# A change to a kernel

A Trainium2 kernel in raw Bass. Each change is traced through the code before it is run; then its result is given, and at the end why.

## The inputs

From the reference program:

~~~python
D_MODEL = 1024
BATCH = 1
SEQ = 128
DEPTH = 1
DEC_BATCH = 1
DEC_SEQ = 512
PAST_LEN = 128
GRID_W = 64
POOL_WIDTH = 512
POOL_GROUPS = 4
POOL_GROUP_DIM = POOL_WIDTH // POOL_GROUPS
POOL_WINDOWS = (2, 4, 8, 16)
N_RET_HEADS = 4
RET_DK = 128
RET_DV = 256
RET_QK_WIDTH = N_RET_HEADS * RET_DK
RET_V_WIDTH = N_RET_HEADS * RET_DV
IN_WIDTH = POOL_WIDTH + 2 * RET_QK_WIDTH + 2 * RET_V_WIDTH
RET_CHUNK = 128
N_BRANCHES = 2
N_EXPERTS = 16
EXPERT_FF = 2816
EC_CAPACITY_FACTOR = 2
ROPE_BASE = 10000.0
EPS = 1e-6
kernel_name = "hybrid_pool_retention_ec_moe_diffusion_step"
_drawn_inputs = setup_inputs
def setup_inputs(seed: int = 0) -> dict:
    key = jax.random.key(seed)
    ks = jax.random.split(key, 26)
    f32 = jnp.float32
    nrm = lambda k, shape, s: jax.random.normal(k, shape, f32) * s
    gamma0 = 1.0 - 2.0 ** (-5.0 - np.arange(N_RET_HEADS, dtype=np.float32))
    decay_init = jnp.asarray(np.log(-np.log(gamma0)).astype(np.float32))
    return {
        "x_prompt": nrm(ks[0], (BATCH, SEQ, D_MODEL), 1.0),
        "x_sample": nrm(ks[1], (DEC_BATCH, DEC_SEQ, D_MODEL), 1.0),
        "c": nrm(ks[2], (DEC_BATCH, D_MODEL), 1.0),
        "state_ret": nrm(ks[3], (DEC_BATCH, DEPTH, 2, N_RET_HEADS, RET_DK, RET_DV), 1.0),
        "c_ctx": nrm(ks[4], (D_MODEL,), 1.0),
        "w_ada": nrm(ks[5], (DEPTH, D_MODEL, 6 * D_MODEL), 0.5 * D_MODEL ** -0.5),
        "b_ada": nrm(ks[6], (DEPTH, 6 * D_MODEL), 0.02),
        "norm1_g": 1.0 + nrm(ks[7], (DEPTH, D_MODEL), 0.02),
        "w_in": nrm(ks[8], (DEPTH, D_MODEL, IN_WIDTH), D_MODEL ** -0.5),
        "w_pool": nrm(ks[9], (DEPTH, POOL_GROUPS, POOL_GROUP_DIM, POOL_GROUP_DIM), POOL_GROUP_DIM ** -0.5),
        "pool_scale": 1.0 + nrm(ks[10], (DEPTH, POOL_WIDTH), 0.02),
        "w_pool_out": nrm(ks[11], (DEPTH, POOL_WIDTH, D_MODEL), POOL_WIDTH ** -0.5),
        "ret_decay": decay_init[None, None, :] + nrm(ks[12], (DEPTH, 2, N_RET_HEADS), 0.05),
        "ret_gn_g": 1.0 + nrm(ks[13], (DEPTH, RET_V_WIDTH), 0.02),
        "w_ret_out": nrm(ks[14], (DEPTH, RET_V_WIDTH, D_MODEL), RET_V_WIDTH ** -0.5),
        "w_branch_gate": nrm(ks[15], (DEPTH, D_MODEL, N_BRANCHES * D_MODEL), D_MODEL ** -0.5),
        "b_branch_gate": nrm(ks[16], (DEPTH, N_BRANCHES * D_MODEL), 0.02),
        "w_out": nrm(ks[17], (DEPTH, D_MODEL, D_MODEL), D_MODEL ** -0.5),
        "norm2_g": 1.0 + nrm(ks[18], (DEPTH, D_MODEL), 0.02),
        "w_router": nrm(ks[19], (DEPTH, D_MODEL, N_EXPERTS), D_MODEL ** -0.5),
        "w_exp_gate": nrm(ks[20], (DEPTH, N_EXPERTS, D_MODEL, EXPERT_FF), D_MODEL ** -0.5),
        "w_exp_up": nrm(ks[21], (DEPTH, N_EXPERTS, D_MODEL, EXPERT_FF), D_MODEL ** -0.5),
        "w_exp_down": nrm(ks[22], (DEPTH, N_EXPERTS, EXPERT_FF, D_MODEL), EXPERT_FF ** -0.5),
        "final_norm_g": 1.0 + nrm(ks[23], (D_MODEL,), 0.02),
    }
def setup_inputs(seed=0):
    import zlib
    import numpy as np
    out = dict(_drawn_inputs(seed))
    spreads = {}
    factors = {'pool_scale': 8.0,
     'ret_gn_g': 8.0,
     'b_branch_gate': 8.0,
     'norm2_g': 8.0,
     'final_norm_g': 2.907}
    for name, (base, spread) in spreads.items():
        noise = np.random.default_rng([zlib.crc32(name.encode()), seed]).standard_normal(out[name].shape)
        drawn = base * np.exp(spread * noise) if base else spread * noise
        out[name] = __import__('jax').numpy.asarray(drawn.astype(out[name].dtype))
    for name, factor in factors.items():
        out[name] = (out[name] * factor).astype(out[name].dtype)
    return out
~~~

## The kernel

This version passes the check below. Parts that the changes do not touch are left out, as marked.

~~~python
import numpy as np
import concourse.bass as bass
from concourse import mybir
from contextlib import ExitStack
F32 = mybir.dt.float32
F32R = mybir.dt.float32r
I32 = mybir.dt.int32
U32 = mybir.dt.uint32
ALU = mybir.AluOpType
ACT = mybir.ActivationFunctionType
AX = mybir.AxisListType
P = 128
D = 1024
KT = D // P
L_S, L_P = 512, 128
NS = L_S // P
NT = NS + 1
T = L_S + L_P
# ... lines 19 to 23 left out
DV = 256
NE = 16
FF = 2816
C_S, C_P = 2 * L_S // NE, 2 * L_P // NE
CAP = C_S + C_P
GRID_W = 64
EPS = 1e-6
WB = 2048
# ... lines 32 to 50 stand in the diff
    i = np.arange(P, dtype=np.float32)
    t = np.zeros((P, C_END), np.float32)
    t[:, C_ID:C_ID + P] = np.eye(P, dtype=np.float32)
# ... lines 54 to 63 left out
    row, col = (tok // GRID_W).astype(np.float32), (tok % GRID_W).astype(np.float32)
# ... lines 65 to 93 left out
        for lt in range(NT + 1):
# ... lines 95 to 113 left out
        for lt in range(NT):
# ... lines 115 to 125 left out
    for lt in range(NT):
# ... lines 127 to 132 left out
        self.at = {u: i for i, (u, _) in enumerate(units)}
# ... lines 134 to 152 left out
def build(nc, x_prompt, x_sample, c, state_ret, c_ctx, w_ada, b_ada, norm1_g, w_in, w_pool, pool_scale,
# ... lines 154 to 156 left out
    with ctx:
        base = 16512
        def at(name, offset, shape, dt=F32):
            return nc.alloc_sbuf_tensor_at(name, shape, dt, offset=base + offset)
        A, X, CC, RT, HT, M0 = 0, 45056, 65536, 116736, 141312, 174080
# ... lines 162 to 203 left out
        kpow = misc("kpow", [P, 2])
        edge = misc("edge", [P, 4, 16])
        mv = misc("mv", [P, NT, 2])
        small = misc("small", [P, 64])
        wr_sb = misc("wr_sb", [P, KT, NE])
        wp_sb = misc("wp_sb", [P, 4, P])
        dead = place[0]
# ... lines 211 to 220 left out
        assert base + place[0] <= 229344, place[0]
        pool_a = at("pool_a", dead, [P, 2, 544])
        gtmp = at("gtmp", dead + 4352, [P, 2, HALF])
        rtmp = at("rtmp", dead + 6912, [P, 2, HALF])
        g1_b = at("g1_b", dead + 9472, [P, 2, D])
        gs2_b = at("gs2_b", dead + 17664, [P, 2, D])
# ... lines 227 to 256 stand in the diff
        y_sq = at("y_sq", CC + 20480, [P, D])
        bank = [ctx.enter_context(nc.psum_tensor(f"bank{i}", [P, 512], F32)) for i in range(8)]
        ada_ps = bank[7]
        h2_dram = nc.dram_tensor("h2_scratch", (T, D), F32, kind="Internal").ap()
        acc_dram = nc.dram_tensor("acc_scratch", (T, D), F32, kind="Internal").ap()
        ada_dram = nc.dram_tensor("ada_scratch", (96, P), F32, kind="Internal").ap()
        def sem(name):
            return ctx.enter_context(nc.semaphore(name))
        s_x = [sem(f"s_x{i}") for i in range(NT)]
        s_cond, s_const, s_decay, s_s0 = sem("s_cond"), sem("s_const"), sem("s_decay"), [sem("s_s0a"), sem("s_s0b")]
        s_pow = sem("s_pow")
# ... lines 268 to 280 left out
        s_kdec, s_qdec = sem("s_kdec"), sem("s_qdec")
        s_state, s_outst, s_stdma = sem("s_state"), sem("s_outst"), sem("s_stdma")
        s_mv, s_osq, s_on = sem("s_mv"), sem("s_osq"), sem("s_on")
        s_adar, s_adaw, s_bc = sem("s_adar"), sem("s_adaw"), sem("s_bc")
        s_gsil, s_gmul, s_ghi, s_glo = sem("s_gsil"), sem("s_gmul"), sem("s_ghi"), sem("s_glo")
        acc_read["state"], acc_read["product"] = s_state, s_gmul
        s_pool, s_pooled = sem("s_pool"), sem("s_pooled")
        s_x2in = [sem(f"s_x2in{i}") for i in range(NT)]
        s_mixfree = sem("s_mixfree")
        dve_step, act_step = sem("dve_step"), sem("act_step")
        s_sh2, s_lg, s_lgt, s_lg_rows = sem("s_sh2"), sem("s_lg"), sem("s_lgt"), sem("s_lg_rows")
# ... lines 292 to 302 stand in the diff
            return x_sample[0, lt * P:(lt + 1) * P, :] if lt < NS else x_prompt[0]
        def w_source(b):
            kind, i = b
            col = {"ada": 0, "u": 0, "q": 512, "k": 1024, "v": 1536, "g": 2560, "sr": D, "ro": 0, "sp": 0, "wo": 0}
            mat = {"ada": w_ada, "sr": w_branch_gate, "sp": w_branch_gate, "ro": w_ret_out, "wo": w_out}
# ... lines 308 to 310 left out
            o = col[kind] + 256 * i
            return m[0, :, o:o + 256].rearrange("(k p) f -> p k f", p=P), 256
        def wait_raw_free(eng, n):
            before = n - RAW_T
            if 0 <= before < WHOLE:
# ... lines 316 to 325 stand in the diff
                                   b_branch_gate[0], b_ada[0])):
                n = v.shape[0] // P
                if first <= i < last:
                    eng.dma_start(vec_rows[row:row + n, :], v.rearrange("(k p) -> k p", p=P)).then_inc(s_cond, 16)
                row += n
            assert row == N_VEC
        @block.sync
        def _(sp):
            sp.dma_start(ident[:], tables[:, C_ID:C_ID + P]).then_inc(s_cond, 16)
            load_vectors(sp, 0, 4)
            for n, b in enumerate(BLOCKS):
                wait_raw_free(sp, n)
                src, width = w_source(b)
                sp.dma_start(raw_t[:, n % RAW_T, :].rearrange("p (k f) -> p k f", f=width), src)\
# ... lines 340 to 359 stand in the diff
            for lt in range(NT):
                sp.wait_ge(s_y, lt + 1)
                dst = y_sample[0, lt * P:(lt + 1) * P, :] if lt < NS else y_prompt[0]
                sp.dma_start(dst, y_tile[:, lt, :]).then_inc(s_out, 16)
            sp.wait_ge(s_out, 16 * NT)
            sp.wait_ge(s_stdma, 16 * 2 * H)
        @block.gpsimd
        def _(pool):
# ... lines 368 to 476 left out
            for y in range(24, 40):
                ct, f = divmod(y - 24, 2)
                pool.wait_ge(s_ghi, y + 1)
                nc.gpsimd.tensor_tensor(act_lo[:, ct, f * HALF:(f + 1) * HALF], rtmp[:, y % 2, :],
                                        act_hi[:, ct, f * HALF:(f + 1) * HALF].bitcast(F32), ALU.subtract).then_inc(s_glo, 1)
# ... lines 482 to 484 left out
            for lt in range(NT):
                pool.wait_ge(s_h2, lt + 1)
                pool.dma_start(acc_dram[lt * P:(lt + 1) * P, :], x2[:, lt, :]).then_inc(s_acc, 16)
                pool.dma_start(h2_dram[lt * P:(lt + 1) * P, :], h2[:, lt % 3, :]).then_inc(s_h2w[lt], 16)
            pool.wait_ge(s_acc, 16 * NT)
# ... lines 490 to 496 stand in the diff
                               ada_row(5, cnd).to_broadcast([n, 8, P])).then_inc(s_g2, 16)
            def hold():
                nc.gpsimd.tensor_tensor(small[:, 62:64], kpow[:], kpow[:], ALU.add).then_inc(s_hold, 1)
            def gather():
                pool.indirect_dma_start(x_rows[:], None, h2_dram, bass.IndirectOffsetOnAxis(idx_gather[:, 0:1], 0))\
                    .then_inc(e_gath, 16)
            def scatter():
                pool.indirect_dma_start(acc_dram, bass.IndirectOffsetOnAxis(idx_scatter[:, 0:1], 0), out_rows[:], None,
                                        compute_op=ALU.add).then_inc(s_acc, 16)
            pool.wait_ge(e_idx, 1)
            hold()
            gather()
# ... lines 509 to 520 stand in the diff
            with pool.Fori(0, NE - 1) as e:
                expert(e, False)
            expert(NE - 1, True)
        def qk_t(s, tr):
# ... lines 525 to 527 left out
            dst = (q_t if kind == "q" else k_t)[:, 2 * i:2 * i + 2, lt * P:(lt + 1) * P]
            nc.scalar.activation(dst, src[:, 0:256].rearrange("p (a b) -> p a b", a=2), ACT.Copy)\
# ... lines 530 to 537 left out
        def _(act):
# ... lines 539 to 651 left out
            for m in range(32, 52):
# ... lines 653 to 667 left out
                for cc in range(4 if kind == "po" else 2):
                    for f in range(2):
# ... lines 670 to 683 left out
                        elif kind in ("sr", "sp"):
# ... lines 685 to 688 left out
                            dst, b0 = (mix, 8) if kind == "sr" else (sig_p, 0)
                            nc.scalar.activation(dst[:, ct, span], src, ACT.Sigmoid, bias=bbg[:, b0 + ct:b0 + ct + 1])\
                              .then_inc(acc_read["act"], 1)
                        elif kind == "po":
# ... lines 693 to 695 left out
                            nc.scalar.activation(act_hi[:, ct, span], rtmp[:, z % 2, :], ACT.Copy).then_inc(s_ghi, 1)
            for m in range(52, 56):
                split(m + 1)
            for lt in range(NT):
                act.wait_ge(s_x2, 3 * NT + lt + 1)
# ... lines 701 to 710 stand in the diff
                        act.wait_ge(s_lg, lt - 1)
# ... lines 712 to 750 stand in the diff
            for lt in range(NT):
                act.wait_ge(s_fin[lt], 16)
                tick(nc.scalar.activation(y_sq[:], y_tile[:, lt, :], ACT.Square, accum_out=small[:, lt:lt + 1]))
            act.wait_ge(s_rstd, 2 + NT + 1)
            nc.scalar.activation(small[:, 16:21], small[:, 8:13], ACT.Sqrt).then_inc(s_sqrt, 1)
        @block.vector
        def _(dve):
            steps = [0]
            def tick(ins):
# ... lines 760 to 916 left out
            for m in range(32, 52):
# ... lines 918 to 932 left out
                for cc in range(4 if kind == "po" else 2):
                    for f in range(2):
# ... lines 935 to 954 left out
                        elif kind == "po":
# ... lines 956 to 962 left out
                            nc.vector.tensor_tensor(rtmp[:, z % 2, :], src, sig_p[:, ct, span], ALU.mult)\
                              .then_inc(acc_read["dve"], 1)
                            dve.wait_ge(acc_read["dve"], DVE_READ[kind, i, cc, f])
                            nc.vector.tensor_tensor(rtmp[:, z % 2, :], rtmp[:, z % 2, :], mix[:, ct, span], ALU.add)\
                              .then_inc(s_gmul, 1)
# ... lines 968 to 974 stand in the diff
                cs = slice(i * 256, (i + 1) * 256)
                src = acc(("wo", i, lt))[:, 0:256]
# ... lines 977 to 981 left out
                nc.vector.tensor_tensor(tmp, src, g1_b[:, cnd, cs], ALU.mult).then_inc(acc_read["dve"], 1)
# ... lines 983 to 988 left out
            def second_norm(lt):
# ... lines 990 to 999 left out
                nc.vector.tensor_tensor(h2[:, lt % 3, :], h2[:, lt % 3, :], sh2_b[cnd][:], ALU.add).then_inc(s_h2, 1)
# ... lines 1001 to 1006 left out
                    if i == 3 and lt >= 1:
                        mean_square(lt - 1)
# ... lines 1009 to 1024 stand in the diff
            tick(nc.vector.reduce_max(small[:, 48:48 + NT], aff[:], AX.X))
            nc.vector.tensor_tensor(aff[:], aff[:], small[:, 48:48 + NT].unsqueeze(2).to_broadcast([P, NT, NE]),
                                    ALU.subtract).then_inc(s_rmax, 1)
            dve.wait_ge(s_rexp, 1)
            tick(nc.vector.reduce_sum(small[:, 48:48 + NT], aff[:], AX.X))
            tick(nc.vector.reciprocal(small[:, 40:40 + NT], small[:, 48:48 + NT]))
            nc.vector.tensor_tensor(aff[:], aff[:], small[:, 40:40 + NT].unsqueeze(2).to_broadcast([P, NT, NE]),
                                    ALU.mult).then_inc(s_aff, 1)
            dve.wait_ge(tr_read["act"], TR_READ_AF)
            for lo, n, cap, c0 in ((0, L_S, C_S, 0), (L_S, L_P, C_P, C_S)):
                src = 0
                for r in range(cap // 8):
# ... lines 1037 to 1040 left out
                    if r + 1 < cap // 8:
                        tick(nc.vector.match_replace(out=aff_t[:, 1 - src, lo:lo + n], in_to_replace=top_v[:, o],
                                                     in_values=cur, imm_value=-1.0))
                        src = 1 - src
            dve.wait_ge(s_top, CAP // 8)
            tick(nc.vector.tensor_copy(top_f[:], top_i[:]))
            nc.vector.tensor_scalar(top_f[:, C_S:CAP], top_f[:, C_S:CAP], float(L_S), None, ALU.add).then_inc(s_top, 1)
            src = tr(("ix", 0, 0))
            nc.vector.tensor_copy(idx_all[:], src[0:CAP, 0:NE]).then_inc(s_idx, 1)
            dve.wait_ge(s_idx, 1)
            nc.vector.tensor_copy(idx_gather[:], idx_all[:, 0:1]).then_inc(e_idx, 1)
# ... lines 1052 to 1104 stand in the diff
            dve.wait_ge(s_fg, 16)
            dve.wait_ge(act_step, 2 * NT)
            nc.vector.tensor_scalar(small[:, 8:13], small[:, 0:NT], 1.0 / D, EPS, ALU.mult, ALU.add).then_inc(s_rstd, 1)
            dve.wait_ge(s_sqrt, 1 + NT + 1)
            tick(nc.vector.reciprocal(small[:, 24:29], small[:, 16:21]))
            for lt in range(NT):
                nc.vector.scalar_tensor_tensor(out=y_tile[:, lt, :], in0=y_tile[:, lt, :], scalar=small[:, 24 + lt:25 + lt],
                                               in1=fg_b[:], op0=ALU.mult, op1=ALU.mult).then_inc(s_y, 1)
        @block.tensor
        def _(pe):
            mm = nc.tensor.matmul
# ... lines 1116 to 1125 left out
            def transpose(dst, src):
                n = src.shape[0]
                return nc.tensor.transpose(dst, src, ident[0:n, 0:n])
            def ada(b):
                n = INDEX["ada", b]
                pe.wait_ge(w_lo_done, n - WHOLE + 1)
                wh = wt_hi[:, n % SPLIT_T, :].rearrange("p (k f) -> p k f", k=KT)
                wl = wt_lo[:, n % SPLIT_T, :].rearrange("p (k f) -> p k f", k=KT)
                pairs = [pr for k in range(KT) for pr in ((sc_hi[:, :, k], wh[:, k, :]), (sc_lo[:, :, k], wh[:, k, :]),
# ... lines 1135 to 1138 left out
            def ada_channels(b):
                pe.wait_ge(acc_read["act"], ACT_READ["ada", b, 0])
                for j in range(2):
                    c0 = 2 * (2 * b + j)
                    ins = transpose(ada_ps[:, c0:c0 + 2], ada_row_sb[b >= 8][:, b % 2, j * P:(j + 1) * P])
                if b in (7, 23):
                    ins.then_inc(ada_done, 1)
            def three(out, pairs, count):
                i = 0
                for a, b in pairs:
                    ins = mm(out, a, b, start=i == 0, stop=i == count - 1)
                    i += 1
                return ins
            def by_tokens(b, hi, lo, after=None):
# ... lines 1153 to 1156 left out
                for lt in range(NT):
# ... lines 1158 to 1163 left out
                    pairs = [pr for k in range(KT) for pr in ((hi[:, k, sl], wh[:, k, :]), (lo[:, k, sl], wh[:, k, :]),
# ... lines 1165 to 1169 left out
            def by_channels(b, hi, lo, kts, width):
                m = INDEX[b]
                pe.wait_ge(w_lo_done, m - WHOLE + 1)
                wh = wt_hi[:, m % SPLIT_T, :].rearrange("p (k f) -> p k f", k=kts)
                wl = wt_lo[:, m % SPLIT_T, :].rearrange("p (k f) -> p k f", k=kts)
                for cc in range(width // P):
                    cs = slice(cc * P, (cc + 1) * P)
                    for f in range(2):
                        o = acc(b + (cc, f))[:, 0:HALF]
                        fs = slice(f * HALF, (f + 1) * HALF)
                        pairs = [pr for k in range(kts) for pr in (
# ... lines 1181 to 1185 left out
            for b in range(WHOLE):
# ... lines 1187 to 1189 left out
                for k in range(KT):
                    ins = mm(o, scond[:, :, k], w[:, k, :], start=k == 0, stop=k == KT - 1)
                ins.then_inc(acc_full, 1)
# ... lines 1193 to 1195 left out
            def h_transpose(lt):
                pe.wait_ge(s_xn, lt + 1)
                for i in range(2):
                    o = tr(("h", lt, i))
# ... lines 1200 to 1205 stand in the diff
                kind, i = QKV[s // NT]
                lt = s % NT
                pe.wait_ge(s_rope, s + 1)
                o = tr(("t", kind, i, lt))
                for a in range(2):
                    src = q_rope[:, s % 2, a * P:(a + 1) * P] if kind == "q" else k_n[:, lt, i * 256 + a * P:i * 256 + (a + 1) * P]
                    ins = transpose(o[:, a * P:(a + 1) * P], src)
                ins.then_inc(tr_full, 1)
# ... lines 1214 to 1222 left out
            def on_transpose(h):
                for lt in range(NT):
                    pe.wait_ge(s_on, NT * h + lt + 1)
                    o = tr(("on", h, lt))
                    for a in range(2):
                        ins = transpose(o[:, a * P:(a + 1) * P], o_raw[:, lt, a * P:(a + 1) * P])
# ... lines 1229 to 1233 left out
            for h in range(H):
# ... lines 1235 to 1242 left out
                for lt in range(NT + 1):
# ... lines 1244 to 1246 left out
                    if lt:
# ... lines 1248 to 1251 left out
                        if t < NS:
                            mm(o, qf[:, t, :], s0[:, h % 2, 0, :] if t == 0 else states[:, t - 1, :], start=False, stop=False)
                            ins = mm(o, qb[:, t, :], s0[:, h % 2, 1, :] if t == 3 else states[:, 3 + 2 - t, :],
# ... lines 1255 to 1262 left out
            for m in range(32, 52):
# ... lines 1264 to 1276 left out
                hi, lo = {"ro": (ret_hi, ret_lo), "po": (py_hi, py_lo)}.get(kind, (act_hi, act_lo))
# ... lines 1278 to 1285 left out
            def h2_transpose(lt):
                pe.wait_ge(s_h2, lt + 1)
                for i in range(2):
                    o = tr(("h2", lt, i))
                    for a in range(4):
# ... lines 1291 to 1297 stand in the diff
            pe.wait_ge(s_const, 16 * N_CONST)
            for lt in range(NT):
                if lt + 1 < NT:
                    h2_transpose(lt + 1)
                pe.wait_ge(tr_read["act"], TR_READ_H2[lt])
                for k in range(KT):
                    ins = mm(bank[lt][0:NE, 0:P], wr_sb[:, k, :], h2_t[:, lt % 2, k * P:(k + 1) * P],
                             start=k == 0, stop=k == KT - 1)
                ins.then_inc(s_lg, 1)
            pe.wait_ge(s_lgt, NT)
            for lt in range(NT):
                ins = transpose(bank[7][:, lt * NE:(lt + 1) * NE], lg_t[:, lt * P:(lt + 1) * P])
            ins.then_inc(s_lg, 1)
            pe.wait_ge(s_aff, 1)
            for i, tiles in ((0, range(NS)), (1, (NS,))):
                o = tr(("af", i, 0))
                for lt in tiles:
                    ins = transpose(o[0:NE, (lt % NS) * P:(lt % NS + 1) * P], aff[:, lt, :])
                ins.then_inc(tr_full, 1)
# ... lines 1317 to 1377 stand in the diff
    out, n = {}, 0
    for u, e in units:
# ... lines 1380 to 1416 left out
~~~

## The check

Each version is built for the chip and then run in the instruction-level simulator with its race detector on. The run must end, and the outputs must be finite and agree with the reference within bounds. A version can fail by a data race, a semaphore race, a deadlock, NaN or inf, wrong values, a read of memory that it has not written, or a refusal by the build. The simulator fills memory that was never written with NaN and refuses most reads of bytes that still belong to an earlier tile.

## Change 1, to the kernel above

~~~diff
--- before.py
+++ after.py
@@ -32,19 +32,12 @@
 RAW_T = 3
 SPLIT_T = 2
 WHOLE = 8
-FB = 352
-NJ = FF // FB
-DQ = 256
-NQ = D // DQ
 FT = FF // P
-FTH = FT // 2
-EB = KT * FB
-assert EB == FTH * DQ
-NB = 2 * NJ + 2 * NQ
-RAW_E = 6
-SPLIT_E = 3
-TILE_EDGE = (0, 2, 5, 8, 11)
-NG = NJ + 2
+GROUP = (0, 6, 12, 18, 22)
+NG = 4
+NB = 24
+SLOTS = 12
+DOWN_AT, DOWN_N = (0, 3, 6, 9), (3, 3, 3, 2)
 C_ID, C_DPL, C_DMI, C_QF, C_QB, C_KP, C_COS, C_SIN, C_EDGE, C_END = (
     0, 128, 256, 384, 512, 640, 642, 642 + 512, 642 + 1024, 642 + 1024 + 64)
 def shape_tables():
@@ -227,30 +220,31 @@
         adar = at("adar", dead + 25856, [96, P])
         assert dead + 25856 + 512 <= 229344 - base
         h2 = at("h2", RT, [P, 3, D])
-        h2_t = at("h2_t", RT + 16384, [P, 2, D])
         x2_sq = at("x2_sq", HT, [P, D])
-        sh2_b = [at("sh2_sample", A + 40960, [P, D]), at("sh2_prompt", dead, [P, D])]
-        lg_t = at("lg_t", HT + 29056, [NE, T])
-        aff = at("aff", HT + 28672, [P, NT, NE])
-        aff_t = at("aff_t", HT, [NE, 2, T])
-        top_v = at("top_v", HT + 5120, [NE, CAP])
-        top_i = at("top_i", HT + 5504, [NE, CAP], U32)
-        top_f = at("top_f", HT + 5888, [NE, CAP])
-        idx_all = at("idx_all", HT + 6272, [CAP, NE], I32)
-        gate_all = at("gate_all", HT + 6336, [CAP, NE])
-        raw_e = at("raw_e", CC, [P, RAW_E, EB])
-        we_hi = [at(f"we_hi{i}", o, [P, EB], F32R) for i, o in enumerate((A, A + 11264, HT + 12288))]
-        we_lo = [at(f"we_lo{i}", o, [P, EB], F32R) for i, o in enumerate((A + 22528, A + 33792, dead + 9472))]
-        xs_hi, xs_lo = at("xs_hi", X, [P, KT, CAP], F32R), at("xs_lo", X + 2560, [P, KT, CAP], F32R)
-        x_rows = at("x_rows", X + 5120, [CAP, D])
-        out_rows = at("out_rows", X + 9216, [CAP, D])
-        g2_rows = at("g2_rows", X + 13312, [CAP, D])
-        silu_g = at("silu_g", X + 17408, [CAP, 2, FB])
-        hid = at("hid", HT + 6400, [CAP, 4 * FB])
-        hd_hi, hd_lo = at("hd_hi", HT + 23552, [P, FT, CAP], F32R), at("hd_lo", dead, [P, FT, CAP], F32R)
-        gate_cur = at("gate_cur", HT + 12160, [CAP, 1])
-        idx_gather = at("idx_gather", HT + 12192, [CAP, 1], I32)
-        idx_scatter = at("idx_scatter", HT + 12224, [CAP, 1], I32)
+        sh2_b = [at("sh2_sample", dead + 26400, [P, D]), at("sh2_prompt", dead, [P, D])]
+        tail = HT + 14336
+        h2_t = at("h2_t", tail, [P, 2, D])
+        hid_t = at("hid_t", tail, [P, FT, CAP])
+        aff_t = at("aff_t", tail + 8192, [NE, 2, T])
+        top_v = at("top_v", tail + 13312, [NE, CAP])
+        top_i = at("top_i", tail + 13696, [NE, CAP], U32)
+        top_f = at("top_f", tail + 14080, [NE, CAP])
+        idx_all = at("idx_all", tail + 14464, [CAP, NE], I32)
+        gate_all = at("gate_all", tail + 14528, [CAP, NE])
+        gate_cur = at("gate_cur", tail + 14592, [CAP, 1])
+        idx_gather = at("idx_gather", tail + 14624, [CAP, 1], I32)
+        idx_scatter = at("idx_scatter", tail + 14656, [CAP, 1], I32)
+        lg_t = at("lg_t", tail + 14720, [NE, T])
+        aff = at("aff", tail + 17280, [P, NT, NE])
+        assert 17280 + NT * NE * 4 <= HT + 32768 - tail
+        ring = [at("ring0", CC, [P, 4 * FF]), at("ring1", A, [P, 4 * FF]), at("ring2", CC + 45056, [P, 4 * FF])]
+        assert CC + 45056 + 16 * FF == tail
+        x_rows = at("x_rows", X, [CAP, D])
+        out_rows = at("out_rows", X + 4096, [CAP, D])
+        g2_rows = at("g2_rows", X + 8192, [CAP, D])
+        silu_g = at("silu_g", X + 12288, [P, FT, CAP])
+        x_t = at("x_t", dead, [P, KT, CAP])
+        out_t = at("out_t", dead + 4352, [P, KT, CAP])
         fg_b = at("fg_b", dead + 26400, [P, D])
         assert dead + 26400 + 4096 <= 229344 - base, dead
         y_tile = at("y_tile", CC, [P, NT, D])
@@ -292,11 +286,13 @@
         s_h2, s_h2w, s_acc = sem("s_h2"), [sem(f"s_h2w{i}") for i in range(NT)], sem("s_acc")
         s_rmax, s_rexp, s_aff = sem("s_rmax"), sem("s_rexp"), sem("s_aff")
         s_top, s_idx = sem("s_top"), sem("s_idx")
-        e_landed = [sem(f"e_landed{i}") for i in range(RAW_E)]
-        e_hi, e_lo, e_used = sem("e_hi"), sem("e_lo"), sem("e_used")
-        e_silu, e_hid, e_tr, e_tr_hi, e_tr_split = (sem(n) for n in ("e_silu", "e_hid", "e_tr", "e_tr_hi", "e_tr_split"))
-        s_hold, s_h2_gone = sem("s_hold"), sem("s_h2_gone")
-        e_out, e_idx, e_gath, s_g2 = sem("e_out"), sem("e_idx"), sem("e_gath"), sem("s_g2")
+        e_landed = [sem(f"e_landed{i}") for i in range(SLOTS)]
+        e_used, e_gfull, e_ufull, e_dfull = sem("e_used"), sem("e_gfull"), sem("e_ufull"), sem("e_dfull")
+        e_silu, e_hid, e_xt, e_x = sem("e_silu"), sem("e_hid"), sem("e_xt"), sem("e_x")
+        e_free = [sem(f"e_free{i}") for i in range(3)]
+        e_osb = {"act": sem("e_osb_act"), "dve": sem("e_osb_dve")}
+        e_outt, e_out = sem("e_outt"), sem("e_out")
+        s_hold, e_idx, e_gath, s_g2 = sem("s_hold"), sem("e_idx"), sem("e_gath"), sem("s_g2")
         s_fin, s_y, s_out = [sem(f"s_fin{i}") for i in range(NT)], sem("s_y"), sem("s_out")
         block = ctx.enter_context(nc.Block())
         def x_dram(lt):
@@ -316,10 +312,12 @@
                 eng.wait_ge(acc_full, ACC.full(("ada", before, 0)))
             elif before >= WHOLE:
                 eng.wait_ge(w_lo_done, before - WHOLE + 1)
-        def e_block(n):
-            if n < 2 * NJ:
-                return (w_exp_gate, w_exp_up)[n % 2], n // 2
-            return w_exp_down, n - 2 * NJ
+        def slot(n):
+            z = n % SLOTS
+            return ring[z // 4][:, z % 4 * FF:(z % 4 + 1) * FF]
+        def down_slot(n):
+            i = n % 4
+            return ring[n % SLOTS // 4][:, DOWN_AT[i] * D:(DOWN_AT[i] + DOWN_N[i]) * D]
         def load_vectors(eng, first, last):
             row = 0
             for i, v in enumerate((c[0], c_ctx, norm1_g[0], norm2_g[0], ret_gn_g[0], pool_scale[0],
@@ -340,20 +338,19 @@
                   .then_inc(w_landed[n % RAW_T], 16)
             with sp.Fori(0, NE) as e:
                 for n in range(NB):
-                    sp.wait_ge(e_lo, e * NB + n + 1)
-                    if n == 4:
-                        sp.wait_ge(s_h2_gone, 1)
-                    m, j = e_block(n)
-                    slot = raw_e[:, n % RAW_E, :]
-                    if n < 2 * NJ:
-                        src = m[0, bass.ds(e, 1), :, j * FB:(j + 1) * FB].rearrange("a (k p) f -> p (a k) f", p=P)
-                        dst = slot.rearrange("p (k f) -> p k f", f=FB)
+                    if n < SLOTS and n % 4 == 0:
+                        sp.wait_ge(e_free[n // 4], 1)
+                    sp.wait_ge(e_used, e * NB + n + 1 + (1 if n >= 16 and n % 4 < 3 else 0))
+                    if n < 16:
+                        m, k = (w_exp_gate, w_exp_up)[n // KT], n % KT
+                        src = m[0, bass.ds(e, 1), k * P:(k + 1) * P, :].rearrange("a p f -> p (a f)")
+                        dst = slot(n)
                     else:
-                        q, part = j // 2, j % 2
-                        src = m[0, bass.ds(e, 1), part * FTH * P:(part + 1) * FTH * P, q * DQ:(q + 1) * DQ]\
+                        t = FT // 2 * ((n - 16) // 4) + DOWN_AT[n % 4]
+                        src = w_exp_down[0, bass.ds(e, 1), t * P:(t + DOWN_N[n % 4]) * P, :]\
                             .rearrange("a (k p) f -> p (a k) f", p=P)
-                        dst = slot.rearrange("p (k f) -> p k f", f=DQ)
-                    sp.dma_start(dst, src).then_inc(e_landed[n % RAW_E], 16)
+                        dst = down_slot(n).rearrange("p (k f) -> p k f", f=D)
+                    sp.dma_start(dst, src).then_inc(e_landed[n % SLOTS], 16)
             sp.wait_ge(s_acc, 16 * NT + 16 * NE)
             for lt in range(NT):
                 sp.dma_start(y_tile[:, lt, :], acc_dram[lt * P:(lt + 1) * P, :]).then_inc(s_fin[lt], 16)
@@ -490,7 +487,7 @@
             for lt in range(NT):
                 pool.wait_ge(s_h2w[lt], 16)
             pool.wait_ge(tr_full, TR.full(("h2", NT - 1, 1)))
-            nc.gpsimd.tensor_copy(small[:, 56:57], kpow[:, 0:1]).then_inc(s_h2_gone, 1)
+            nc.gpsimd.tensor_copy(small[:, 56:57], kpow[:, 0:1]).then_inc(e_free[2], 1)
             pool.dma_start(fg_b[:], final_norm_g.rearrange("(a n) -> a n", a=1).to_broadcast([P, D])).then_inc(s_fg, 16)
             for cnd, lo, n in ((0, 0, C_S), (1, C_S, C_P)):
                 pool.dma_start(g2_rows[lo:lo + n, :].rearrange("p (j q) -> p j q", j=8),
@@ -509,12 +506,12 @@
             def expert(e, last):
                 if not last:
                     pool.wait_ge(e_idx, 2 * e + 2)
-                    pool.wait_ge(e_tr, NG * e + NG)
+                    pool.wait_ge(e_xt, 2 * e + 2)
                     pool.wait_ge(s_hold, 2 * e + 1)
                     hold()
                     gather()
                 pool.wait_ge(e_idx, 2 * e + 3 if not last else 2 * e + 2)
-                pool.wait_ge(e_out, NQ * e + 2 * NQ)
+                pool.wait_ge(e_out, 2 * e + 2)
                 pool.wait_ge(s_hold, 2 * e + 2 if not last else 2 * e + 1)
                 hold()
                 scatter()
@@ -701,10 +698,6 @@
                 tick(nc.scalar.activation(x2_sq[:], x2[:, lt, :], ACT.Square, accum_out=small[:, lt:lt + 1]))
                 act.wait_ge(s_rstd, 3 + lt)
                 nc.scalar.activation(small[:, 16 + lt:17 + lt], small[:, 8 + lt:9 + lt], ACT.Sqrt).then_inc(s_sqrt, 1)
-            def e_split(e, n):
-                act.wait_ge(e_landed[n % RAW_E], (e * (NB // RAW_E) + n // RAW_E + 1) * 16)
-                act.wait_ge(e_used, e * NB + n + 1)
-                nc.scalar.activation(we_hi[n % SPLIT_E][:], raw_e[:, n % RAW_E, :], ACT.Copy).then_inc(e_hi, 1)
             for lt in range(NT):
                 for i in range(2):
                     if lt >= 2 and i == 0:
@@ -712,39 +705,31 @@
                     src = tr(("h2", lt, i))
                     nc.scalar.activation(h2_t[:, lt % 2, i * 512:(i + 1) * 512], src[:, :], ACT.Copy)\
                       .then_inc(tr_read["act"], 1)
-                if lt == 1 or lt == 2:
-                    e_split(0, lt - 1)
             act.wait_ge(s_rmax, 1)
             nc.scalar.activation(aff[:], aff[:], ACT.Exp).then_inc(s_rexp, 1)
             for i, n in ((0, L_S), (1, L_P)):
                 src = tr(("af", i, 0))
                 nc.scalar.activation(aff_t[:, 0, i * L_S:i * L_S + n], src[0:NE, 0:n], ACT.Copy).then_inc(tr_read["act"], 1)
-            def tr_hi(e, g):
-                act.wait_ge(e_tr, NG * (e + 1) + g + 1)
-                dst, n = (xs_hi, 4) if g >= NJ else (hd_hi, TILE_EDGE[g % 4 + 1] - TILE_EDGE[g % 4])
-                t0 = 4 * (g - NJ) if g >= NJ else FTH * (g // 4) + TILE_EDGE[g % 4]
-                nc.scalar.activation(dst[:, t0:t0 + n, :], bank[5 + g % 2][:, 0:n * CAP].rearrange("p (a b) -> p a b", a=n),
-                                     ACT.Copy).then_inc(e_tr_hi, 1 if not (isinstance(e, int) and e < 0 and g == NJ) else NJ + 1)
-            e_split(0, 2)
-            tr_hi(-1, NJ)
-            tr_hi(-1, NJ + 1)
-            act.wait_ge(s_idx, 2)
-            nc.scalar.activation(small[:, 61:62], small[:, 24:25], ACT.Copy).then_inc(e_silu, NJ)
+            def x_to_t(e):
+                for i in range(2):
+                    act.wait_ge(e_xt, 2 * e + i + 1)
+                    nc.scalar.activation(x_t[:, 4 * i:4 * i + 4, :],
+                                         bank[i][:, 0:4 * CAP].rearrange("p (a b) -> p a b", a=4), ACT.Copy).then_inc(e_x, 1)
+            x_to_t(0)
             def expert(e, last):
-                for n in range(NB):
-                    j = n // 2
-                    if n < 2 * NJ and n % 2 == 0:
-                        act.wait_ge(e_used, e * NB + n + 1 + SPLIT_E)
-                        act.wait_ge(e_hid, NJ * e + NJ + j - 1)
-                        nc.scalar.activation(silu_g[:, j % 2, :], bank[j % 2][0:CAP, 0:FB], ACT.Silu).then_inc(e_silu, 1)
-                    if n in TR_AFTER:
-                        g = TR_AFTER[n]
-                        if g < NJ or not last:
-                            tr_hi(e, g)
-                    if n + SPLIT_E < NB:
-                        e_split(e, n + SPLIT_E)
-                    elif not last:
-                        e_split(e + 1, n + SPLIT_E - NB)
+                for g in range(NG):
+                    n = GROUP[g + 1] - GROUP[g]
+                    if g < NG - 1:
+                        act.wait_ge(e_gfull, 3 * e + g + 1)
+                    else:
+                        act.wait_ge(e_used, SLOTS + NB * e + 8)
+                    nc.scalar.activation(silu_g[:, GROUP[g]:GROUP[g + 1], :],
+                                         bank[g][:, 0:n * CAP].rearrange("p (a b) -> p a b", a=n), ACT.Silu).then_inc(e_silu, 1)
+                if not last:
+                    x_to_t(e + 1)
+                act.wait_ge(e_used, SLOTS + NB * e + NB)
+                nc.scalar.activation(out_t[:, 4:8, :], bank[3][:, 0:4 * CAP].rearrange("p (a b) -> p a b", a=4), ACT.Copy)\
+                  .then_inc(e_osb["act"], 1)
             with act.Fori(0, NE - 1) as e:
                 expert(e, False)
             expert(NE - 1, True)
@@ -968,7 +953,7 @@
                             z += 1
             dve.wait_ge(s_glo, z)
             nc.vector.tensor_copy(small[:, 61:62], kpow[:, 0:1]).then_inc(s_mixfree, 1)
-            nc.vector.tensor_copy(small[:, 59:60], kpow[:, 0:1]).then_inc(e_lo, RAW_E)
+            nc.vector.tensor_copy(small[:, 59:60], kpow[:, 0:1]).then_inc(e_free[0], 1)
             dve.wait_ge(s_bc, 64)
             def residual(i, lt):
                 cnd = int(lt == NS)
@@ -1009,16 +994,10 @@
             mean_square(NT - 1)
             second_norm(NT - 2)
             second_norm(NT - 1)
-            def e_split(e, n):
-                dve.wait_ge(e_hi, e * NB + n + 1)
-                nc.vector.tensor_tensor(we_lo[n % SPLIT_E][:], raw_e[:, n % RAW_E, :],
-                                        we_hi[n % SPLIT_E][:].bitcast(F32), ALU.subtract).then_inc(e_lo, 1)
             dve.wait_ge(s_h2, NT)
             for lt in range(NT):
                 dve.wait_ge(s_lg, lt + 1)
                 nc.vector.tensor_copy(lg_t[:, lt * P:(lt + 1) * P], bank[lt][0:NE, 0:P]).then_inc(s_lgt, 1)
-                if lt == 1 or lt == 3:
-                    e_split(0, lt // 2)
             dve.wait_ge(s_lg, NT + 1)
             nc.vector.tensor_copy(aff[:], bank[7][:, 0:NT * NE].rearrange("p (a b) -> p a b", a=NT)).then_inc(s_lg_rows, 1)
             dve.wait_ge(s_lg_rows, 1)
@@ -1052,53 +1031,34 @@
             src = tr(("ga", 0, 0))
             nc.vector.tensor_copy(gate_all[:], src[0:CAP, 0:NE]).then_inc(s_idx, 1)
             dve.wait_ge(s_idx, 2)
-            def tr_lo(e, g, inc=1):
-                dve.wait_ge(e_tr_hi, NG * (e + 1) + g + 1)
-                hi, lo, n = (xs_hi, xs_lo, 4) if g >= NJ else (hd_hi, hd_lo, TILE_EDGE[g % 4 + 1] - TILE_EDGE[g % 4])
-                t0 = 4 * (g - NJ) if g >= NJ else FTH * (g // 4) + TILE_EDGE[g % 4]
-                nc.vector.tensor_tensor(lo[:, t0:t0 + n, :], bank[5 + g % 2][:, 0:n * CAP].rearrange("p (a b) -> p a b", a=n),
-                                        hi[:, t0:t0 + n, :].bitcast(F32), ALU.subtract).then_inc(e_tr_split, inc)
-            e_split(0, 2)
-            tr_lo(-1, NJ, NJ + 1)
-            tr_lo(-1, NJ + 1)
-            nc.vector.tensor_copy(small[:, 58:59], kpow[:, 0:1]).then_inc(e_hid, NJ)
-            nc.vector.tensor_copy(small[:, 57:58], kpow[:, 0:1]).then_inc(e_out, NQ)
             dve.wait_ge(s_g2, 32)
             def expert(e, last):
                 if not last:
                     dve.wait_ge(e_gath, 16 * e + 16)
                     nc.vector.tensor_copy(idx_gather[:], idx_all[:, bass.ds(e + 1, 1)]).then_inc(e_idx, 1)
-                for n in range(NB):
-                    j = n // 2
-                    if n < 2 * NJ and n % 2:
-                        dve.wait_ge(e_used, e * NB + n + 1 + SPLIT_E)
-                        dve.wait_ge(e_silu, NJ * e + NJ + j + 1)
-                        g = j - 3 - (j % 4 == 3)
-                        dve.wait_ge(e_tr, NG * e + (NG + g + 1 if g >= 0 else NJ + g + 1))
-                        nc.vector.tensor_tensor(hid[:, (j % 4) * FB:(j % 4 + 1) * FB], silu_g[:, j % 2, :],
-                                                bank[2 + j % 2][0:CAP, 0:FB], ALU.mult).then_inc(e_hid, 1)
-                    if n == 11:
-                        dve.wait_ge(s_acc, 16 * NT + 16 * e)
-                        col = slice(e, e + 1) if isinstance(e, int) else bass.ds(e, 1)
-                        nc.vector.tensor_copy(idx_scatter[:], idx_all[:, col]).then_inc(e_idx, 1)
-                        nc.vector.tensor_copy(gate_cur[:], gate_all[:, col]).then_inc(s_idx, 1)
-                    if n in TR_AFTER:
-                        g = TR_AFTER[n]
-                        if g < NJ or not last:
-                            tr_lo(e, g)
-                    if n >= 2 * NJ and n % 2:
-                        q = (n - 2 * NJ) // 2
-                        dve.wait_ge(e_used, e * NB + n + 1 + SPLIT_E)
-                        if q == 0:
-                            dve.wait_ge(s_idx, e + 3)
-                        nc.vector.scalar_tensor_tensor(
-                            out=out_rows[:, q * DQ:(q + 1) * DQ], in0=bank[DOWN_BANK[q % 2]][0:CAP, 0:DQ],
-                            scalar=gate_cur[:, 0:1], in1=g2_rows[:, q * DQ:(q + 1) * DQ],
-                            op0=ALU.mult, op1=ALU.mult).then_inc(e_out, 1)
-                    if n + SPLIT_E < NB:
-                        e_split(e, n + SPLIT_E)
-                    elif not last:
-                        e_split(e + 1, n + SPLIT_E - NB)
+                for g in range(NG):
+                    n = GROUP[g + 1] - GROUP[g]
+                    if g < NG - 1:
+                        dve.wait_ge(e_ufull, 3 * e + g + 1)
+                    else:
+                        dve.wait_ge(e_used, SLOTS + NB * e + 16)
+                    dve.wait_ge(e_silu, NG * e + g + 1)
+                    nc.vector.tensor_tensor(hid_t[:, GROUP[g]:GROUP[g + 1], :], silu_g[:, GROUP[g]:GROUP[g + 1], :],
+                                            bank[4 + g][:, 0:n * CAP].rearrange("p (a b) -> p a b", a=n), ALU.mult)\
+                      .then_inc(e_hid, 1)
+                dve.wait_ge(s_acc, 16 * NT + 16 * e)
+                col = slice(e, e + 1) if isinstance(e, int) else bass.ds(e, 1)
+                nc.vector.tensor_copy(idx_scatter[:], idx_all[:, col]).then_inc(e_idx, 1)
+                nc.vector.tensor_copy(gate_cur[:], gate_all[:, col]).then_inc(s_idx, 1)
+                dve.wait_ge(e_dfull, e + 1)
+                nc.vector.tensor_copy(out_t[:, 0:4, :], bank[2][:, 0:4 * CAP].rearrange("p (a b) -> p a b", a=4))\
+                  .then_inc(e_osb["dve"], 1)
+                dve.wait_ge(s_idx, e + 3)
+                for i in range(2):
+                    dve.wait_ge(e_outt, 2 * e + i + 1)
+                    nc.vector.scalar_tensor_tensor(
+                        out=out_rows[:, i * 512:(i + 1) * 512], in0=bank[6 + i][0:CAP, :], scalar=gate_cur[:, 0:1],
+                        in1=g2_rows[:, i * 512:(i + 1) * 512], op0=ALU.mult, op1=ALU.mult).then_inc(e_out, 1)
             with dve.Fori(0, NE - 1) as e:
                 expert(e, False)
             expert(NE - 1, True)
@@ -1200,6 +1160,8 @@
                     for a in range(4):
                         k = 4 * i + a
                         ins = transpose(o[:, a * P:(a + 1) * P], xn[:, lt % 2, k * P:(k + 1) * P])
+                        if lt == 0 and k == 0:
+                            ins.then_inc(e_used, SLOTS)
                     ins.then_inc(tr_full, 1)
             h_transpose(0)
             def qk_transpose(s):
@@ -1291,7 +1253,7 @@
                         k = 4 * i + a
                         ins = transpose(o[:, a * P:(a + 1) * P], h2[:, lt % 3, k * P:(k + 1) * P])
                         if k == 0 and lt == 0:
-                            ins.then_inc(e_used, SPLIT_E)
+                            ins.then_inc(e_free[1], 1)
                     ins.then_inc(tr_full, 1)
             h2_transpose(0)
             pe.wait_ge(acc_read["dve"], DVE_READ["wo", 3, NT - 1])
@@ -1317,61 +1279,72 @@
             pe.wait_ge(s_top, CAP // 8 + 1)
             transpose(tr(("ix", 0, 0))[0:CAP, 0:NE], top_f[:]).then_inc(tr_full, 1)
             transpose(tr(("ga", 0, 0))[0:CAP, 0:NE], top_v[:]).then_inc(tr_full, 1)
-            def group(e, g):
-                if g >= NJ:
-                    pe.wait_ge(e_gath, 16 * e + 32)
-                else:
-                    pe.wait_ge(e_hid, NJ * e + NJ + g + 1)
-                if not (isinstance(e, int) and e < 0):
-                    pe.wait_ge(e_tr_split, NG * e + NG + g - 1)
-                n = 4 if g >= NJ else TILE_EDGE[g % 4 + 1] - TILE_EDGE[g % 4]
-                for i in range(n):
-                    t = 4 * (g - NJ) + i if g >= NJ else TILE_EDGE[g % 4] + i
-                    src = (x_rows if g >= NJ else hid)[:, t * P:(t + 1) * P]
-                    ins = transpose(bank[5 + g % 2][:, i * CAP:(i + 1) * CAP], src)
-                ins.then_inc(e_tr, NJ + 1 if isinstance(e, int) and e < 0 and g == NJ else 1)
+            def x_transpose(e):
+                pe.wait_ge(e_gath, 16 * e + 16)
+                for i in range(2):
+                    for a in range(4):
+                        k = 4 * i + a
+                        ins = transpose(bank[i][:, a * CAP:(a + 1) * CAP], x_rows[:, k * P:(k + 1) * P])
+                    ins.then_inc(e_xt, 1)
+            def out_transpose():
+                for i in range(2):
+                    for a in range(4):
+                        ins = transpose(bank[6 + i][0:CAP, a * P:(a + 1) * P], out_t[:, 4 * i + a, :])
+                    ins.then_inc(e_outt, 1)
+            def landed(e, n):
+                pe.wait_ge(e_landed[n % SLOTS], 32 * e + 16 * (n // SLOTS) + 16)
+            def hidden(e, n, first):
+                k, up = n % KT, n // KT
+                landed(e, n)
+                w = slot(n)
+                for t in range(FT):
+                    g = t // 6
+                    if k == 0 and t == 12 and not first:
+                        if not up:
+                            pe.wait_ge(e_osb["act"], e)
+                            pe.wait_ge(e_osb["dve"], e)
+                        else:
+                            pe.wait_ge(e_out, 2 * e)
+                    o = bank[4 * up + g][:, (t - GROUP[g]) * CAP:(t - GROUP[g] + 1) * CAP]
+                    ins = mm(o, w[:, t * P:(t + 1) * P], x_t[:, k, :], start=k == 0 and t == GROUP[g], stop=k == KT - 1,
+                             skip_group_check=True)
+                    if k == KT - 1 and t + 1 == GROUP[g + 1] and g < NG - 1:
+                        ins.then_inc(e_ufull if up else e_gfull, 1)
+                ins.then_inc(e_used, 1)
+            def down(e, n):
+                landed(e, n)
+                w = down_slot(n).rearrange("p (k f) -> p k f", f=D)
+                for i in range(DOWN_N[n % 4]):
+                    t = FT // 2 * ((n - 16) // 4) + DOWN_AT[n % 4] + i
+                    if t in GROUP:
+                        pe.wait_ge(e_hid, NG * e + GROUP.index(t) + 1)
+                    for j in range(KT):
+                        o = bank[2 + j // 4][:, j % 4 * CAP:(j % 4 + 1) * CAP]
+                        ins = mm(o, w[:, i, j * P:(j + 1) * P], hid_t[:, t, :], start=t == 0 and j % 4 == 0, stop=t == FT - 1,
+                                 skip_group_check=True)
+                        if t == FT - 1 and j == 3:
+                            ins.then_inc(e_dfull, 1)
+                ins.then_inc(e_used, 1)
+            def expert(e, first, last):
+                pe.wait_ge(e_x, 2 * e + 2)
+                for n in range(2 * KT):
+                    hidden(e, n, first)
+                    if n == 1 and not first:
+                        out_transpose()
+                pe.wait_ge(e_silu, NG * e + NG)
+                for n in range(2 * KT, NB):
+                    down(e, n)
+                    if n == 18 and not last:
+                        x_transpose(e + 1)
             pe.wait_ge(s_idx, 2)
-            group(-1, NJ)
-            group(-1, NJ + 1)
-            def expert(e, last):
-                for n in range(NB):
-                    j = n // 2
-                    pe.wait_ge(e_lo, e * NB + n + 1 + RAW_E)
-                    wh, wl = we_hi[n % SPLIT_E][:], we_lo[n % SPLIT_E][:]
-                    if n < 2 * NJ:
-                        if n == 0:
-                            pe.wait_ge(e_tr_split, NG * e + NG)
-                        if n % 2 == 0:
-                            pe.wait_ge(e_silu, NJ * e + NJ + j - 1)
-                        else:
-                            pe.wait_ge(e_hid, NJ * e + NJ + j - 1)
-                        o = bank[2 * (n % 2) + j % 2][0:CAP, 0:FB]
-                        wh, wl = (w.rearrange("p (k f) -> p k f", k=KT) for w in (wh, wl))
-                        pairs = [pr for k in range(KT) for pr in (
-                            (xs_hi[:, k, :], wh[:, k, :]), (xs_lo[:, k, :], wh[:, k, :]), (xs_hi[:, k, :], wl[:, k, :]))]
-                        three(o, pairs, 3 * KT).then_inc(e_used, 1)
-                    else:
-                        q, part = (n - 2 * NJ) // 2, n % 2
-                        if part == 0:
-                            pe.wait_ge(e_out, NQ * e + NQ + q - 1)
-                        if q == 0:
-                            pe.wait_ge(e_tr_split, NG * e + NG + 4 + 4 * part)
-                        o = bank[DOWN_BANK[q % 2]][0:CAP, 0:DQ]
-                        wh, wl = (w.rearrange("p (k f) -> p k f", k=FTH) for w in (wh, wl))
-                        for i in range(FTH):
-                            t = part * FTH + i
-                            for z, (a, b) in enumerate(((hd_hi, wh), (hd_lo, wh), (hd_hi, wl))):
-                                ins = mm(o, a[:, t, :], b[:, i, :], start=t == 0 and z == 0, stop=t == FT - 1 and z == 2)
-                        ins.then_inc(e_used, 1)
-                    if n in TR_AFTER:
-                        g = TR_AFTER[n]
-                        if g < NJ or not last:
-                            group(e, g)
-            with pe.Fori(0, NE - 1) as e:
-                expert(e, False)
-            expert(NE - 1, True)
-DOWN_BANK = (4, 7)
-TR_AFTER = {**{2 * g + 2: g for g in range(NJ)}, 2 * NJ + 3: NJ, 2 * NJ + 4: NJ + 1}
+            x_transpose(0)
+            expert(0, True, False)
+            with pe.Fori(1, NE - 1) as e:
+                expert(e, False, False)
+            expert(NE - 1, False, True)
+            pe.wait_ge(e_osb["act"], NE)
+            pe.wait_ge(e_osb["dve"], NE)
+            out_transpose()
 N_CONST = 6
 N_VEC = 108
 def _counts(units, engine):
~~~

### Trace

1. Hunks in order.
 - Constants: FB/DQ/RAW_E/SPLIT_E give way to GROUP (0,6,12,18,22), NG=4, NB=24, SLOTS=12, DOWN_AT/DOWN_N.
 - Layout: h2_t, aff_t, top_*, idx_*, lg_t and aff move to `tail`; sh2_sample moves to dead+26400; three rings of 45056 bytes; x_t and out_t in `dead`; x_rows, out_rows, g2_rows and silu_g in X.
 - Semaphores: e_landed[12], e_free[3], e_gfull, e_ufull, e_dfull, e_xt, e_x, e_osb, e_outt.
 - sync: 16 row blocks and 8 down blocks per expert.
 - gpsimd: e_free[2]; the expert waits on e_xt and e_out.
 - scalar: Silu, x_to_t, half of out_t. vector: hid_t, the other half, out_rows.
 - tensor: plain F32 matmuls with the weights stationary; e_used is seeded with 12 in h_transpose, e_free[1] in h2_transpose.

2. Bytes. tail = 141312+14336 = 155648. ring0 is 65536..110592, ring1 0..45056, ring2 110592..155648, equal to tail as asserted. Inside tail: h2_t ends at 8192, aff_t at 13312, top_v at 13632, top_i at 14016, top_f at 14400, idx_all at 14528, gate_all at 14592, then three 4-byte columns, lg_t 14720..17280, aff to 17600; the room is 18432. hid_t is 22·80·4 = 7040. silu_g ends at X+19328, under 20480. x_t is 2560 bytes at dead and out_t ends at dead+6912. These areas are disjoint where they live together.

3. Does ring0 load over live CC data? The loader waits `e_free[0]`, raised after `dve.wait_ge(s_glo, z)`. Old slots 0..3 covered exactly 65536..110592 behind an increment at this same point. The branch products are finished by s_glo, so mix and sig_p have been consumed.

4. ring1 starts at A as soon as the first h2 transpose completes. The Trainium skill's TensorE page states that matmuls start and complete in program order, so every earlier matmul has finished reading. sh2_sample, which second_norm still reads for later tiles, used to sit at A+40960; it now sits at dead+26400, outside the ring. fg_b shares that address, but its load follows `tr_full` for the last h2 tile, which follows all s_h2 increments. adar ends at dead+26368. The instruction that loads sh2 is left out; the printed lines show no conflict for its new address.

5. ring2 covers h2 and x2_sq. e_free[2] follows all s_h2w and the last h2 transpose. x2_sq writes precede sqrt, second_norm and s_h2, so they are covered. Does the moved h2_t overwrite anything read late? It is written after tr_full of an h2 transpose, issued on the tensor queue after the printed earlier stages. hid_t over h2_t comes after the router, by e_ufull.

6. Ring reuse. Block N needs block N-12 used: the count is 12+(N-12)+1 = N+1, which is the wait. Down block 16 covers ring1 columns 0..3072, so it touches row slots 4 and 5; its wait is 18 = 12 + six blocks, through block 5. Block 17 (3072..6144) touches slots 5 and 6, wait 19, through block 6. Block 18 waits 20, through 7. Block 19 (9216..11264) needs only slot 7, wait 20. Next expert's n=4 waits 29, meaning old block 16 is used; n=5 (2816..5632) touches downs 16 and 17 and waits for 17; n=6 for 18; n=7 for 19. All hold.

7. e_landed: each slot gets 32 per expert. The second DMA on a slot is issued only after PE used the first, and PE waited for that full count, so no wait can be met by two transfers' partial counts. The DMA page's warning about a shared semaphore therefore does not bite.

8. PSUM groups. Gate uses banks 0..3 and up 4..7, six 80-column areas each, 480 of 512. `start=k == 0 and t == GROUP[g]` clears the bank bits once; t=1 at k=0 has start false. Does it add to old data? The Trainium skill's PSUM page says a matmul without first_mm overwrites where the bit is clear, so it overwrites, and k=1 adds. Down does the same with `start=t == 0 and j % 4 == 0` in banks 2 and 3. The tiles run 0,3,6,9 then 11,14,17,20, with 3,3,3,2 each: 22.

9. Bank hand-over. Down follows `e_silu ≥ 4e+4`, freeing banks 0..3. x_transpose(e+1) after n=18 takes banks 0 and 1, not the down banks. Next expert begins with `e_x ≥ 2e+2`, so banks 0 and 1 have been read; bank 2 at t=12 waits both e_osb for e copies. Bank 3 follows. out_transpose after n=1 takes banks 6 and 7, whose up groups were read by e_hid waited for in down (t=12, t=18). Up bank 6 at n=8, t=12 waits e_out 2e. ACT reads bank 3 for group 3 at e_used 12+24e+8, after n=7; DVE reads bank 7 at +16, after n=15. DVE reads bank 2 after e_dfull while PE writes bank 3. No shared bank remains.

10. Shared SBUF. x_t is rewritten after e_xt of the next expert, issued after all hidden matmuls. silu_g and hid_t are rewritten after the next expert's gfull/ufull, past PE's down reads and e_hid waits. out_t is rewritten after e_dfull or full e_used, past out_transpose. x_rows is gathered again after e_xt 2e+2. out_rows is rewritten after s_acc 16NT+16e. gate_cur is read after `s_idx ≥ e+3`: two before, plus one per expert.

11. Can the loop lock? DVE of expert e-1 ends waiting e_outt 2e, which PE raises in expert e after n=1. PE reaches there needing e_x(e) and e_osb e. e_osb comes before DVE's e_outt wait. e_x(e) needs gather e, needing e_idx 2e from DVE's start of expert e-1 and pool's scatter e-2, which needs e_out from expert e-2, released at n=1 of e-1. The chain descends. Last expert: e_idx is 1+30+1 = 32 = 2·15+2; the final out_transpose waits e_osb 16 and gives e_outt 32. First expert skips the previous-output waits.

12. Removed pieces: e_split gates and priming copies served only removed buffers. act_step ticks are unchanged, so `2 * NT` still fits. y_tile and y_sq over ring0 come after all scatters, hence after PE's last read.

13. Operands: F32 into matmul is not reduced precision; vector instructions have one PSUM input; gpsimd touches no PSUM; the row rearrange merges a size-1 axis with f, as the down one does with k.

14. Weighing: the riskiest new access is a down block straddling two row slots, closed by `+ (1 if n >= 16 and n % 4 < 3 else 0)`. The remaining doubt is the unseen sh2 load and builder handling of the new calls. The forecast is a pass.

Verdict before the run: it passes the check (chance of passing: 84 in 100).

### Result

The version passed the check. It also gave the right result on a Trainium2 chip.

## Why change 1 passed

A near version failed with a semaphore race:

~~~text
SemaphoreRace: PE (I-7560) increments semaphore 194:e_used from 12 to 13 and is not ordered after SP (I-333)'s wait for it >= 9, which can be met by Pool (I-739) (incremented it to 12) and also by this update: on hardware the wait may pass after either.
~~~

From that version to this one:

~~~diff
--- before.py
+++ after.py
@@ -290,4 +290,5 @@
         e_used, e_gfull, e_ufull, e_dfull = sem("e_used"), sem("e_gfull"), sem("e_ufull"), sem("e_dfull")
         e_silu, e_hid, e_xt, e_x = sem("e_silu"), sem("e_hid"), sem("e_xt"), sem("e_x")
+        e_free = [sem(f"e_free{i}") for i in range(3)]
         e_osb = {"act": sem("e_osb_act"), "dve": sem("e_osb_dve")}
         e_outt, e_out = sem("e_outt"), sem("e_out")
@@ -338,4 +339,6 @@
             with sp.Fori(0, NE) as e:
                 for n in range(NB):
+                    if n < SLOTS and n % 4 == 0:
+                        sp.wait_ge(e_free[n // 4], 1)
                     sp.wait_ge(e_used, e * NB + n + 1 + (1 if n >= 16 and n % 4 < 3 else 0))
                     if n < 16:
@@ -485,5 +488,5 @@
                 pool.wait_ge(s_h2w[lt], 16)
             pool.wait_ge(tr_full, TR.full(("h2", NT - 1, 1)))
-            nc.gpsimd.tensor_copy(small[:, 56:57], kpow[:, 0:1]).then_inc(e_used, 4)
+            nc.gpsimd.tensor_copy(small[:, 56:57], kpow[:, 0:1]).then_inc(e_free[2], 1)
             pool.dma_start(fg_b[:], final_norm_g.rearrange("(a n) -> a n", a=1).to_broadcast([P, D])).then_inc(s_fg, 16)
             for cnd, lo, n in ((0, 0, C_S), (1, C_S, C_P)):
@@ -951,5 +954,5 @@
             dve.wait_ge(s_glo, z)
             nc.vector.tensor_copy(small[:, 61:62], kpow[:, 0:1]).then_inc(s_mixfree, 1)
-            nc.vector.tensor_copy(small[:, 59:60], kpow[:, 0:1]).then_inc(e_used, 4)
+            nc.vector.tensor_copy(small[:, 59:60], kpow[:, 0:1]).then_inc(e_free[0], 1)
             dve.wait_ge(s_bc, 64)
             def residual(i, lt):
@@ -1158,4 +1161,6 @@
                         k = 4 * i + a
                         ins = transpose(o[:, a * P:(a + 1) * P], xn[:, lt % 2, k * P:(k + 1) * P])
+                        if lt == 0 and k == 0:
+                            ins.then_inc(e_used, SLOTS)
                     ins.then_inc(tr_full, 1)
             h_transpose(0)
@@ -1249,5 +1254,5 @@
                         ins = transpose(o[:, a * P:(a + 1) * P], h2[:, lt % 3, k * P:(k + 1) * P])
                         if k == 0 and lt == 0:
-                            ins.then_inc(e_used, 4)
+                            ins.then_inc(e_free[1], 1)
                     ins.then_inc(tr_full, 1)
             h2_transpose(0)
~~~

The place most easily broken is `e_used`, which paces the weight loads on the sync engine and also counts the PE's finished blocks. It holds because every printed increment is now on PE. `ins.then_inc(e_used, SLOTS)` on the first h transpose seeds 12, and each block adds 1. The TensorE page says matmuls complete in program order, and its transpose is a matmul, so the count only passes 12 after the seed. The three buffer permissions sit apart in `e_free`, each raised once by one engine and waited for at 1.

In the near version Pool, DVE and PE each gave `then_inc(e_used, 4)`. For `e` = 0 and n = 8 the loader waits for 9, with no `e_free` wait. Pool raised the count to 12, and PE's step from 12 to 13, likely the first used block, is not ordered after that wait. The message points to the deciding rule: an update that a wait did not count, but that could meet it in place of one that it counted, must be ordered after the wait or after the updates that the wait counted. Block 0 needs its own slot, not block 8's load, so nothing makes PE follow the wait. In the passing version the seed alone already meets 9, on the same engine as the later step. Whether the near version would go wrong on a chip was not run.

The trace in hindsight. The forecast was right. Steps 6, 9 and 11 carried it: the ring counts, the bank hand-over and the cycle check recount correctly. They do not ask which engines raise `e_used`. Step 6 uses the seed of 12 as given, and step 7 asks about mixed increments only for `e_landed`, so the real risk was passed over and step 14 named another. Step 8 is false in "six 80-column areas each": banks 3 and 7 hold group 18..22, four areas, 320 columns. Step 12 is too broad in "served only removed buffers": the priming copies that raised `e_silu`, `e_hid` and `e_out` offset semaphores that the new version keeps, and dropping them is safe because the new waits, such as `NG * e + g + 1` and `2 * e + 2`, count without that offset. Step 4 left the sh2 load unseen, and step 14 kept that and the builder's handling of the new calls as doubts; the pass settles both for this version.

To carry over. When one semaphore both seeds free slots and counts used ones, list every engine that increments it, and check that every update that a `wait_ge` does not count, but that could meet it in place of one that it counts, is ordered after that wait or after the updates that the wait counts.
